# A change to a kernel

A Trainium2 kernel in raw Bass for eight cores. Each change is traced through the code before it is run; then its result is given, and at the end why.

## The inputs

From the reference program:

~~~python
D_MODEL = 2048
BATCH = 1
SEQ = 512
DEPTH = 1
DEC_BATCH = 8
DEC_SEQ = 16
PAST_LEN = 1024
CHUNK = 64
HEAD_DIM = 128
H_FOX = 8
H_BAND = 8
W_FOX = H_FOX * HEAD_DIM
W_BAND = H_BAND * HEAD_DIM
LEFT_CHUNKS = 8
BAND_CHUNKS = LEFT_CHUNKS + 1
BAND_WINDOW = LEFT_CHUNKS * CHUNK
REL_MAX = 128
Q_BLOCK = 128
N_KEYS = 128
N_EXPERTS = N_KEYS * N_KEYS
PEER_HEADS = 8
PEER_TOPK = 16
PEER_QDIM = 256
PEER_HALF = PEER_QDIM // 2
PEER_BLOCK = 128
EPS = 1e-6
FORGET_BIAS = 3.0
ADA_SCALE = 0.5
C_IN = 3 * W_FOX + H_FOX + 3 * W_BAND + 2 * D_MODEL
kernel_name = 'fox_band_peer_adaln_streaming_step'
_drawn_inputs = setup_inputs
def setup_inputs(seed: int = 0) -> dict:
    key = jax.random.key(seed)
    ks = jax.random.split(key, 24)
    nrm = lambda k, shape, s: jax.random.normal(k, shape, jnp.float32) * s
    band_len = min(BAND_WINDOW, PAST_LEN)
    return {
        'x_prompt': nrm(ks[0], (BATCH, SEQ, D_MODEL), 1.0),
        'x_sample': nrm(ks[1], (DEC_BATCH, DEC_SEQ, D_MODEL), 1.0),
        'c_prompt': nrm(ks[2], (BATCH, D_MODEL), 1.0),
        'c_sample': nrm(ks[3], (DEC_BATCH, D_MODEL), 1.0),
        'cache_fox_k': nrm(ks[4], (DEPTH, DEC_BATCH, PAST_LEN, H_FOX, HEAD_DIM), 1.0),
        'cache_fox_v': nrm(ks[5], (DEPTH, DEC_BATCH, PAST_LEN, H_FOX, HEAD_DIM), 1.0),
        'cache_fox_logf': jax.nn.log_sigmoid(FORGET_BIAS + nrm(ks[6], (DEPTH, DEC_BATCH, PAST_LEN, H_FOX), 1.0)),
        'cache_band_k': nrm(ks[7], (DEPTH, DEC_BATCH, band_len, H_BAND, HEAD_DIM), 1.0),
        'cache_band_v': nrm(ks[8], (DEPTH, DEC_BATCH, band_len, H_BAND, HEAD_DIM), 1.0),
        'w_ada': nrm(ks[9], (DEPTH, D_MODEL, 6 * D_MODEL), ADA_SCALE * D_MODEL ** -0.5),
        'b_ada': nrm(ks[10], (DEPTH, 6 * D_MODEL), 0.01),
        'norm_mix': 1.0 + nrm(ks[11], (DEPTH, D_MODEL), 0.01),
        'norm_ffn': 1.0 + nrm(ks[12], (DEPTH, D_MODEL), 0.01),
        'w_in': nrm(ks[13], (DEPTH, D_MODEL, C_IN), D_MODEL ** -0.5),
        'b_forget': FORGET_BIAS + nrm(ks[14], (DEPTH, H_FOX), 0.5),
        'rel_bias': nrm(ks[15], (DEPTH, H_BAND, 2 * REL_MAX + 1), 0.5),
        'w_branch_fox': nrm(ks[16], (DEPTH, W_FOX, D_MODEL), W_FOX ** -0.5),
        'w_branch_band': nrm(ks[17], (DEPTH, W_BAND, D_MODEL), W_BAND ** -0.5),
        'w_out': nrm(ks[18], (DEPTH, D_MODEL, D_MODEL), D_MODEL ** -0.5),
        'w_query': nrm(ks[19], (DEPTH, D_MODEL, PEER_HEADS * PEER_QDIM), D_MODEL ** -0.5),
        'sub_keys': nrm(ks[20], (DEPTH, PEER_HEADS, 2, N_KEYS, PEER_HALF), PEER_HALF ** -0.5),
        'expert_u': nrm(ks[21], (DEPTH, N_EXPERTS, D_MODEL), D_MODEL ** -0.5),
        'expert_v': nrm(ks[22], (DEPTH, N_EXPERTS, D_MODEL), 1.0),
        'norm_final': 1.0 + nrm(ks[23], (D_MODEL,), 0.01),
    }
def setup_inputs(seed=0):
    import zlib
    import numpy as np
    out = dict(_drawn_inputs(seed))
    spreads = {}
    factors = {'cache_fox_logf': 13.344,
     'cache_band_k': 2.686,
     'norm_mix': 5.972,
     'norm_ffn': 11.108,
     'rel_bias': 2.801,
     'norm_final': 33.128}
    for name, (base, spread) in spreads.items():
        noise = np.random.default_rng([zlib.crc32(name.encode()), seed]).standard_normal(out[name].shape)
        drawn = base * np.exp(spread * noise) if base else spread * noise
        out[name] = __import__('jax').numpy.asarray(drawn.astype(out[name].dtype))
    for name, factor in factors.items():
        out[name] = (out[name] * factor).astype(out[name].dtype)
    return out
~~~

## The kernel

This version passes the check below. Parts that the changes do not touch are left out, as marked.

~~~python
from contextlib import ExitStack
import numpy as np
import concourse.bass as bass
from concourse import mybir
F32 = mybir.dt.float32
F32R = mybir.dt.float32r
U32 = mybir.dt.uint32
ALU = mybir.AluOpType
ACT = mybir.ActivationFunctionType
AX = mybir.AxisListType
P = 128
CORES = 8
D = 2048
DC = D // P
TP = 512
NB, TS = 8, 16
CH = TP // CORES
OWN = TS + CH
T = TS + TP
# ... lines 20 to 26 left out
WIDE = 512
NBLK = D // WIDE
# ... lines 29 to 35 left out
ADA_FIRST = 2 * NBLK
ADA_LATE = ADA_BLOCKS - 2
ADA_ORDER = [half * NBLK + j for j in range(NBLK) for half in (1, 0)] + list(range(ADA_FIRST, ADA_BLOCKS))
CHUNKS = DC // NBLK
PARTS = 4
# ... lines 41 to 46 stand in the diff
class Chip:
    def __init__(self, nc, ctx):
        self.nc, self.ctx = nc, ctx
# ... lines 50 to 55 left out
        self.full_at = []
    def sb(self, name, shape, dt=F32, ctx=None):
        return (ctx or self.ctx).enter_context(self.nc.sbuf_tensor(name, shape, dt))
    def sem(self, name):
        return self.nc.alloc_semaphore(name=name)
# ... lines 61 to 73 left out
    def full_slot(self, dve):
        u = self.emptied
        self.emptied += 1
        dve.wait_ge(*self.full_at[u])
        return self.slot(u)
class WeightStream:
    def __init__(self, c, plan):
        self.c, self.plan = c, plan
        self.raw = c.sb("weight_raw", [P, RAW, TILE])
        self.hi = [c.sb(f"weight_hi{s}", [P, TILE], F32R) for s in range(SPLIT)]
        self.lo = [c.sb(f"weight_lo{s}", [P, TILE], F32R) for s in range(SPLIT)]
        self.loaded = [c.sem(f"weight_loaded{s}") for s in range(RAW)]
        self.rounded = c.sem("weight_rounded")
        self.divided = {who: c.sem(f"weight_divided_{who}") for who in ("pool", "dve")}
        self.split_used, self.whole_used = c.sem("weight_split_used"), c.sem("weight_whole_used")
        self.count = []
        self.cut = []
        seen = {"whole": 0, "split": 0, "pool": 0, "dve": 0}
        for kind, _ in plan:
            both = "whole" if kind == "whole" else "split"
            self.count.append(seen[both])
            self.cut.append(seen[kind])
# ... lines 96 to 103 stand in the diff
            if n >= RAW:
                before = n - RAW
                kind = self.plan[before][0]
                if kind == "whole":
                    sp.wait_ge(self.whole_used, self.count[before] + 1)
                else:
                    sp.wait_ge(self.divided[kind], self.cut[before] + 1)
# ... lines 111 to 145 stand in the diff
    k = {n: c.sb(f"const_{n}", list(inp[n].shape)) for n in names}
    at = 0
# ... lines 148 to 151 left out
class Ada:
    def __init__(self, c, ws, k):
        self.c, self.ws, self.k = c, ws, k
# ... lines 155 to 161 left out
    def multiply_tile(self, pe, n, i):
# ... lines 163 to 171 left out
        mm.then_inc(self.ws.whole_used, 1)
# ... lines 173 to 175 left out
    def copy(self, dve, n):
        dve.wait_ge(self.ws.whole_used, self.last_tile[n] + 1)
        if n >= 2:
            dve.wait_ge(*self.c.full_at[self.turned_slot[n - 2]])
        dve.tensor_copy(self.rows[n % 2][:], self.c.bank(4 + n % 2)).then_inc(self.rows_ready, 1)
    def turn(self, pe, n):
        c = self.c
        a, _ = c.take_slot(pe)
# ... lines 184 to 197 left out
        a, _ = c.full_slot(dve)
# ... lines 199 to 211 left out
    def store(self, act, n, read):
        m = n - ADA_FIRST
        act.wait_ge(self.c.out_read, read)
        act.dma_start(self.dram[m], self.staged[:]).then_inc(self.stored, 16)
# ... lines 216 to 222 stand in the diff
        chunk, at = i * KPT + kk, slice(kk * WIDE, (kk + 1) * WIDE)
        pe.matmul(out, x_hi(chunk), w_hi[:, at], start=(chunk == 0), stop=False, skip_group_check=True)
        pe.matmul(out, x_hi(chunk), w_lo[:, at], start=False, stop=False, skip_group_check=True)
        mm = pe.matmul(out, x_lo(chunk), w_hi[:, at], start=False, stop=(chunk == tiles * KPT - 1), skip_group_check=True)
    mm.then_inc(ws.split_used, 1)
def whole_product(ws, pe, out, x, tiles):
    for i in range(tiles):
        w = ws.next_whole(pe)
        for kk in range(KPT):
            chunk = i * KPT + kk
# ... lines 233 to 239 stand in the diff
        w_hi, w_lo = ws.next_split(pe)
        for kk in range(kt):
            chunk, at = i * kt + kk, slice(kk * P, (kk + 1) * P)
            for j, (w, x) in enumerate(((w_hi, x_hi), (w_hi, x_lo), (w_lo, x_hi))):
                for h in range(2):
# ... lines 245 to 251 stand in the diff
    for e in range(2):
        out = c.take_slot(pe)
        for i in range(CHUNKS):
            chunk, at = j * CHUNKS + i, slice((e * CHUNKS + i) * P, (e * CHUNKS + i + 1) * P)
            for way, (w, x) in enumerate(((w_hi, x_hi), (w_hi, x_lo), (w_lo, x_hi))):
                for h in range(2):
                    mm = pe.matmul(out[h][:, 0:HALF], w[:, at], x[:, chunk, h * HALF:(h + 1) * HALF],
                                   start=(i == 0 and way == 0), stop=(i == CHUNKS - 1 and way == 2))
        if e == 0:
            mm.then_inc(c.out_ready, 1)
# ... lines 262 to 268 stand in the diff
    parts = [(j, u) for j in range(NBLK - 1) for u in range(PARTS)]
    for tile in range(ADA_FIRST * WIDE_TILES):
        n, i = divmod(tile, WIDE_TILES)
        steps.append(("ada", n, i))
        if i == 0 and n:
            steps.append(("ada_turn", n - 1))
# ... lines 275 to 280 left out
    ada = [(n, i) for n in range(ADA_FIRST, ADA_LATE) for i in range(WIDE_TILES)]
    gate = [(g, i) for g in range(2 * NBLK) for i in range(WIDE_TILES)]
    turns, stores = [], []
    def some_ada(count):
# ... lines 285 to 290 left out
        for n, i in ada[:count]:
            steps.append(("ada", n, i))
            if i == WIDE_TILES - 1:
                turns.append(n)
        del ada[:count]
    def some_gate(count):
        for g, i in gate[:count]:
            steps.append(("gate", g, i))
            if i == WIDE_TILES - 1:
                stores.append(("gate_store", g))
# ... lines 301 to 307 stand in the diff
    for p in range(2, 2 * PAIRS):
        for m in range(4):
            steps.append(("kv", p, m))
# ... lines 311 to 317 left out
            if m == 3:
                stores.append(("kv_store", p))
            steps.append((("scores", "turn_v", "turn", "values")[m], p - 1))
# ... lines 321 to 327 stand in the diff
    for step in (("scores", last), ("turn_v", last), ("turn", last), ("s_scores", 1), ("values", last), ("s_vrows", 1),
                 ("s_turn", 1), ("s_values", 1), ("s_back", 1)):
        steps.append(step)
        some_ada(0)
        some_gate(3)
    some_ada(0)
    return steps
# ... lines 335 to 340 stand in the diff
    past = (PAST, BW)
    with ExitStack() as tmp:
        sb = lambda name, shape, dt=F32: c.sb(name, shape, dt, tmp)
        with ExitStack() as before:
            x = c.sb("x_features", [P, DC, T], F32, before)
        xm_hi, xm_lo = (sb(f"xm_{n}", [P, DC, T], F32R) for n in ("hi", "lo"))
        mult = sb("x_mult", [P, DC, 2])
# ... lines 348 to 350 left out
        value = shared[:, 0:4 * T].rearrange("p (b t) -> p b t", t=T)
# ... lines 352 to 366 left out
        rstd = sb("x_rstd", [P, T])
        lg = rstd[0:H, :]
        z, mn, ex = lg, s_prob[0:H, 0:T], s_prob[0:H, T:2 * T]
# ... lines 370 to 372 left out
        (scored, maxed, exped, recip, probed, f_step, f_act, zeroed, past_in, s_bias_in, logf_stored, pad_ready) = (
            c.sem(n) for n in ("scored", "maxed", "exped", "recip", "probed", "forget_step", "forget_act", "q_pad_zeroed",
# ... lines 375 to 382 stand in the diff
        gate_read, gate_full = c.sem("gate_read"), {}
        gate_stored = c.sem("gate_stored")
        bias_in = [c.sem(f"band_bias_in{b}") for b in range(2)]
        kv_stored = [c.sem(f"kv_stored{b}") for b in range(2)]
# ... lines 387 to 412 stand in the diff
                            pool.tensor_tensor(xm_lo[:, i, :], value[:, i % 4, :], xm_hi[:, i, :].bitcast(F32),
                                               ALU.subtract).then_inc(lo_pool, 1)
                    elif step == ("part", NBLK - 1, PARTS - 1):
# ... lines 416 to 421 stand in the diff
                own = lambda buf: lambda i: buf[:, i, 0:OWN]
# ... lines 423 to 429 stand in the diff
                    mm.then_inc(summed, 1)
                c.full_at.append((summed, DC))
                pe.wait_ge(ada.cond_ready, 1)
                for step in steps:
                    name = step[0]
                    if name == "part":
                        j, u = step[1], step[2]
                        if u == 0:
                            pe.wait_ge(lo_pool, (j + 1) * CHUNKS // 2)
                            pe.wait_ge(lo_dve, (j + 1) * CHUNKS // 2)
# ... lines 440 to 472 left out
                    elif name == "gate":
                        g, i = step[1], step[2]
                        if i == 0 and g:
# ... lines 476 to 482 stand in the diff
                            kv_slot[step[1]] = c.filled
                    elif name == "ada":
                        if step[2] == 0 and steps.index(step) > steps.index(("s_scores", 0)):
                            pe.wait_ge(exped, place[("s_scores", 0)] + 1)
                        ada.multiply_tile(pe, step[1], step[2])
# ... lines 488 to 515 left out
                    elif name == "turn":
                        p = step[1]
                        a, _ = c.take_slot(pe)
                        pe.wait_ge(probed, place[("scores", p)] + 1)
# ... lines 520 to 534 left out
                    elif name == "s_scores":
# ... lines 536 to 538 left out
                        pe.wait_ge(ada.rows_ready, sum(s[0] == "ada" for s in steps[:steps.index(step)]) // WIDE_TILES)
# ... lines 540 to 549 left out
                        for j in range(nbk):
                            for odd in range(2):
                                for gh in range(2):
# ... lines 553 to 558 left out
                                    mm.then_inc(ws.whole_used, 1)
# ... lines 560 to 578 left out
                    elif name == "s_turn":
# ... lines 580 to 582 left out
                        pe.wait_ge(probed, place[("s_scores", r)] + 1)
# ... lines 584 to 591 left out
                    elif name == "s_values":
# ... lines 593 to 596 left out
                        for n, t in enumerate([nk, *range(nk)]):
                            tile = v_rows if t == nk else ws.next_whole(pe)
                            for g in range(PAIRS):
                                pair, both = slice(g * PW, (g + 1) * PW), slice(2 * g * HD, 2 * (g + 1) * HD)
                                lhs = s_prob_t[0:TS, nk, pair] if t == nk else s_prob_t[:, t, pair]
                                mm = pe.matmul(a[pair, 0:2 * HD], lhs, tile[:, both], start=(n == 0), stop=(n == nk),
# ... lines 603 to 609 stand in the diff
                        pe.wait_ge(c.out_read, probs["o", step[1]])
                        for odd in range(2):
# ... lines 612 to 614 left out
            @block.scalar
            def _(act):
# ... lines 617 to 639 stand in the diff
                            act.wait_ge(normed_ready, i + 1)
                            if i >= 4:
                                act.wait_ge(*lo_done[i - 4])
                            act.activation(value[:, i % 4, TS:T], x[:, i, TS:T], ACT.Identity, scale=mult[:, i, 0:1],
# ... lines 644 to 649 stand in the diff
                            act.dma_start(bias[:, b, :], inp["band_bias"][b]).then_inc(bias_in[b], 16)
                    elif name == "forget":
# ... lines 652 to 662 left out
                    elif name == "scores":
# ... lines 664 to 666 left out
                        if step[1] == PAIRS - 1:
                            act.wait_ge(exped, i + 1)
                            act.dma_start(k["mask"][:], inp["band_mask"]).then_inc(mask_in, 16)
                        elif PAIRS <= step[1] < 2 * PAIRS - 2:
                            b = step[1] % 2
                            act.dma_start(bias[:, b, :], inp["band_bias"][step[1] - PAIRS + 2]).then_inc(bias_in[b], 16)
                        elif step[1] == 2 * PAIRS - 1:
                            act.dma_start(s_bias[:, 0:L[1]], inp["sample_bias"]).then_inc(s_bias_in, 16)
# ... lines 675 to 687 left out
                act.wait_ge(ada.stored, 16 * (ADA_LATE - ADA_FIRST))
                act.wait_ge(logf_stored, 16)
            @block.vector
            def _(dve):
                def read(op):
                    op.then_inc(c.out_read, 1)
                def softmax(i, scores, p_out):
# ... lines 695 to 697 left out
                    dve.tensor_reduce(stat[:, 0:1], scores, AX.X, ALU.max, negate=True).then_inc(maxed, 1)
                    dve.wait_ge(exped, i + 1)
# ... lines 700 to 705 stand in the diff
                    op = dve.tensor_scalar(rstd[:, h * HALF:(h + 1) * HALF], sums[h][:, 0:HALF], 1.0 / D, EPS,
                                           ALU.mult, ALU.add)
                op.then_inc(var, 1)
                dve.wait_ge(var, 1)
                dve.sem_inc(c.out_read, 1)
# ... lines 711 to 722 stand in the diff
                        group = slice(j * CHUNKS, (j + 1) * CHUNKS)
                        dve.wait_ge(c.out_read, c.emptied)
                        dve.scalar_tensor_tensor(out=mult[:, group, :], in0=ada.features[:, DC + j * CHUNKS:DC + (j + 1) * CHUNKS, :],
                                                 scalar=1.0, in1=k["norm_mix"][:, group].unsqueeze(2).broadcast_to([P, CHUNKS, 2]),
                                                 op0=ALU.add, op1=ALU.mult).then_inc(mult_ready, 1)
                        for i in range(j * CHUNKS, (j + 1) * CHUNKS):
                            dve.wait_ge(affine, i + 1)
                            dve.tensor_copy(xm_hi[:, i, :], value[:, i % 4, :]).then_inc(hi, 1)
                            if i % 2:
                                dve.wait_ge(hi, i + 1)
                                dve.tensor_tensor(xm_lo[:, i, :], value[:, i % 4, :], xm_hi[:, i, :].bitcast(F32),
                                                  ALU.subtract).then_inc(lo_dve, 1)
                    elif name == "part":
                        j, u = step[1], step[2]
                        if j:
                            dve.wait_ge(c.out_read, emptied["part", j - 1, u])
# ... lines 739 to 753 left out
                    elif name == "forget":
# ... lines 755 to 757 left out
                        dve.tensor_scalar(z[:, HALF:T], b[0:H, 0:HALF], k["b_forget"][:], None, ALU.add).then_inc(f_step, 1)
                        dve.wait_ge(f_step, 1)
                        dve.sem_inc(c.out_read, 1)
                        dve.tensor_scalar(mn, z[:], 0.0, None, ALU.min).then_inc(f_step, 1)
# ... lines 762 to 774 stand in the diff
                    elif name == "forget_turn":
                        a, _ = c.full_slot(dve)
# ... lines 777 to 787 left out
                    elif name == "gate" and step[2] == WIDE_TILES - 1:
                        g = step[1]
                        dve.wait_ge(ws.split_used, gate_full[g])
# ... lines 791 to 793 left out
                    elif name == "kv":
# ... lines 795 to 801 left out
                        read(dve.tensor_copy(kv[:, p % 2, m, HALF:T], b[:, 0:HALF]))
                    elif name == "ada" and step[2] == WIDE_TILES - 1:
# ... lines 804 to 809 stand in the diff
                        slot = c.full_slot(dve)
                        for a in range(2):
                            op = dve.tensor_copy(v_tok[:, a].rearrange("p t d -> p (t d)"), slot[a])
                        read(op)
                    elif name == "turn":
                        a, _ = c.full_slot(dve)
                        read(dve.tensor_copy(prob_t[:].rearrange("p t q -> p (t q)"), a))
                    elif name == "values":
# ... lines 818 to 828 stand in the diff
                        dve.tensor_copy(v_rows[:, 0:512], a[0:TS, :])
                        read(dve.tensor_copy(v_rows[:, 512:1024], b[0:TS, :]))
                    elif name == "s_turn":
# ... lines 832 to 849 left out
def third_stage(c, inp, ws, ada, k, y_t, gate_rows, x_own, idx_t, gate_t, x_norm, ada_rows):
    nc = c.nc
    with ExitStack() as tmp:
# ... lines 853 to 856 left out
        part = square[:, 0:2 * WIDE].rearrange("t (b n) -> t b n", n=WIDE)
# ... lines 858 to 877 left out
        sem = {n: c.sem(f"third_{n}") for n in ("gated", "scaled", "x2", "squares", "root", "xn", "modulated", "shifted", "step", "exp", "found")}
        end = len(ws.plan)
        first_query = c.emptied + 2 * NBLK + 2 + NBLK + 2
        def query_slot(eng, n, which):
            u = first_query + 3 * n + which
            eng.wait_ge(*c.full_at[u])
            return c.slot(u)[0]
        ada.late = ada_rows
        with nc.Block() as block:
            @block.sync
            def _(sp):
# ... lines 889 to 891 left out
                sp.dma_start(x_own[:], inp["x_own"]).then_inc(small_in, 16)
                early = ADA_LATE - ADA_FIRST
                sp.dma_start(ada_rows[:, 0:early * WIDE].rearrange("t (n c) -> t n c", c=WIDE),
                             ada.dram[0:early].rearrange("n t c -> t n c")).then_inc(ada_in, 16)
                sp.dma_start(gain[:], inp["norm_ffn"].broadcast_to([OWN, D])).then_inc(small_in, 16)
                sp.dma_start(keys[:], inp["sub_keys"]).then_inc(small_in, 16)
# ... lines 898 to 953 left out
            def _(act):
# ... lines 955 to 962 left out
                act.activation(col[:, 1:2], col[:, 1:2], ACT.Sqrt).then_inc(sem["root"], 1)
# ... lines 964 to 979 left out
            def _(dve):
# ... lines 981 to 989 left out
                for g in range(2 * NBLK):
# ... lines 991 to 995 left out
                    else:
                        dve.tensor_tensor(part[:, g % 2], a[0:OWN, :], sig[:, r, at], ALU.mult).then_inc(sem["scaled"], 1)
# ... lines 998 to 1002 left out
                for n in range(NBLK):
# ... lines 1004 to 1007 left out
                    dve.tensor_tensor(x_own[:, at], x_own[:, at], part[:, n % 2], ALU.add).then_inc(sem["x2"], 1)
                scale_at = slice(2 * D, 3 * D)
                dve.scalar_tensor_tensor(out=gain[:], in0=ada_rows[:, scale_at], scalar=1.0, in1=gain[:],
                                         op0=ALU.add, op1=ALU.mult).then_inc(sem["scaled"], 1)
# ... lines 1012 to 1014 left out
                dve.tensor_scalar(col[:, 1:2], col[:, 0:1], 1.0 / D, EPS, ALU.mult, ALU.add).then_inc(sem["xn"], 1)
                dve.wait_ge(sem["root"], 1)
                dve.reciprocal(col[:, 2:3], col[:, 1:2]).then_inc(sem["xn"], 1)
                dve.wait_ge(sem["xn"], 2)
                for first in range(0, NBLK, 2):
                    blocks = [slice(n * WIDE, (n + 1) * WIDE) for n in (first, first + 1)]
                    for at in blocks:
                        dve.scalar_tensor_tensor(out=x_norm[:, at], in0=x_own[:, at], scalar=col[:, 2:3], in1=gain[:, at],
                                                 op0=ALU.mult, op1=ALU.mult).then_inc(sem["xn"], 1)
# ... lines 1024 to 1030 left out
                    op.then_inc(sem["step"], 1)
                    done[0] += 1
                    dve.wait_ge(sem["step"], done[0])
                def retrieve(n):
# ... lines 1035 to 1072 left out
                    dve.tensor_tensor(best[:, hs], best[:, hs], most[:, hs, :].broadcast_to([OWN, 2, TOPK]),
                                      ALU.subtract).then_inc(sem["shifted"], 1)
# ... lines 1075 to 1085 left out
                dve.scalar_tensor_tensor(out=found[:, 0, :], in0=found[:, 0, :], scalar=float(NKEY), in1=found[:, 1, :],
                                         op0=ALU.mult, op1=ALU.add).then_inc(sem["found"], 1)
# ... lines 1088 to 1092 left out
                dve.tensor_tensor(chosen[:, 2], best[:], total[:, 1].unsqueeze(2).broadcast_to([OWN, H, TOPK]),
                                  ALU.mult).then_inc(sem["found"], 1)
# ... lines 1095 to 1100 left out
def expert_stage(c, inp, ws, ada_rows, k, x_own, idx_t, gate_t, x_norm, y_out):
    nc = c.nc
    with ExitStack() as tmp:
        sb = lambda name, shape, dt=F32: c.sb(name, shape, dt, tmp)
        rows = sb("expert_rows", [P, RING, D])
        x_hi, x_lo = (sb(f"token_{n}", [P, D], F32R) for n in ("hi", "lo"))
# ... lines 1107 to 1115 left out
        (cleared, x_split, picked, spread, dotted, zeroed, gelu, gated, widened, summed, copied, joined, added, done, square_done, root, stored) = (
            c.sem(f"expert_{n}") for n in ("cleared", "x_split", "picked", "spread", "dotted", "zeroed", "gelu", "gated", "widened", "summed",
                                            "copied", "joined", "added", "done", "square", "root", "stored"))
        with nc.Block() as block:
            @block.sync
            def _(sp):
                sp.dma_start(gain, inp["norm_final"].broadcast_to([OWN, D])).then_inc(gain_in, 16)
                for i, half in enumerate((slice(0, D // 2), slice(D // 2, D))):
                    sp.wait_ge(done, 4 + i)
                    sp.dma_start(y_out[:, half], x_norm[:, half]).then_inc(stored, 16)
                sp.wait_ge(stored, 32)
            @block.gpsimd
            def _(pool):
                for buf in (x_hi, x_lo):
                    pool.memset(buf[:].bitcast(F32), 0.0).then_inc(cleared, 1)
                for i in range(2 * OWN):
                    if i >= RING:
# ... lines 1133 to 1135 left out
                        else:
                            pool.wait_ge(summed, before - OWN + 1)
# ... lines 1138 to 1143 left out
            def _(pe):
# ... lines 1145 to 1157 left out
                for t in range(OWN):
# ... lines 1159 to 1165 left out
                    mm.then_inc(summed, 1)
# ... lines 1167 to 1171 left out
            def _(act):
# ... lines 1173 to 1180 left out
                for n in range(NBLK):
                    act.wait_ge(added, n + 1)
                    at = slice(n * WIDE, (n + 1) * WIDE)
                    act.activation(square[:, at], x_own[:, at], ACT.Square, accum_out=col[:, 3 + n:4 + n]).then_inc(square_done, 1)
                act.wait_ge(done, 2)
                act.activation(col[:, 1:2], col[:, 1:2], ACT.Sqrt).then_inc(root, 1)
            @block.vector
            def _(dve):
                dve.wait_ge(x_split, 1)
                dve.tensor_tensor(x_lo[0:OWN, :], x_norm[:], x_hi[0:OWN, :].bitcast(F32), ALU.subtract).then_inc(x_split, 1)
# ... lines 1191 to 1198 left out
                dve.tensor_tensor(weight[:], weight[:], gate_t[:], ALU.mult).then_inc(gated, 1)
# ... lines 1200 to 1206 left out
                dve.wait_ge(summed, OWN)
# ... lines 1208 to 1210 left out
                for n, at in enumerate(blocks):
                    dve.wait_ge(joined, n + 1)
                    dve.tensor_tensor(square[:, at], c.bank(4 + n)[0:OWN, :], ada_rows[:, 3 * D + n * WIDE:3 * D + (n + 1) * WIDE],
                                      ALU.mult).then_inc(copied, 1)
# ... lines 1215 to 1219 left out
                dve.tensor_scalar(col[:, 1:2], col[:, 0:1], 1.0 / D, EPS, ALU.mult, ALU.add).then_inc(done, 1)
                dve.wait_ge(root, 1)
# ... lines 1222 to 1224 left out
                for half in (slice(0, D // 2), slice(D // 2, D)):
                    dve.scalar_tensor_tensor(out=x_norm[:, half], in0=x_own[:, half], scalar=col[:, 2:3], in1=gain[:, half],
                                             op0=ALU.mult, op1=ALU.mult).then_inc(done, 1)
# ... lines 1228 to 1230 left out
def build(nc, inp, proj, logf, y_out):
    with ExitStack() as ctx:
        c = Chip(nc, ctx)
        plan, counts, last_tile, whole = [], {}, {}, 0
        source = {"forget": ("w_forget", "pool"), "query": ("w_query_in", "dve"), "kv": ("w_kv", "pool"),
                  "part": ("w_kv_first", "pool"), "ada": ("w_ada", "whole"), "gate": ("w_gate", "dve")}
        for step in mix_schedule():
# ... lines 1238 to 1242 left out
                plan += [("whole", tiles[i]) for i in range(n)]
                whole += n
                continue
            array, kind = source[step[0]]
            if step[0] == "ada":
                plan.append((kind, inp[array][ADA_ORDER[step[1]] * WIDE_TILES + step[2]]))
                whole += 1
                last_tile[step[1]] = whole - 1
                continue
# ... lines 1252 to 1257 stand in the diff
            whole += inp[array].shape[0]
        for n in range(ADA_LATE, ADA_BLOCKS):
            plan += [("whole", inp["w_ada"][n * WIDE_TILES + i]) for i in range(WIDE_TILES)]
            whole += WIDE_TILES
            last_tile[n] = whole - 1
        k = load_consts(c, inp, CONSTS)
        ws = WeightStream(c, plan)
        ws.mix_from = mix_from
        ada = Ada(c, ws, k)
        ada.last_tile, ada.turned_slot = last_tile, {}
# ... lines 1268 to 1282 left out
def shared_layout(a):
# ... lines 1284 to 1288 left out
    part = {"fq": w_in[:, 0:w], "fk": w_in[:, w:2 * w], "fv": w_in[:, 2 * w:f0], "bq": w_in[:, f1:f1 + w],
# ... lines 1290 to 1334 left out
def core_layout(a, core):
# ... lines 1336 to 1345 left out
    for n, length in (("fox", PAST), ("band", BW)):
        key, val = a[f"cache_{n}_k"][0][core], a[f"cache_{n}_v"][0][core]
        caches[f"{n}_k"] = np.ascontiguousarray(key.reshape(length // 512, 512, 2, 2, 2, HD).transpose(
            0, 4, 2, 5, 3, 1)).reshape(-1, P, TILE)
# ... lines 1350 to 1356 stand in the diff
        "mask": np.concatenate([fox_mask, fox_mask]), "band_mask": np.ascontiguousarray(band_mask),
        "cum_mask": np.ascontiguousarray(cum.reshape(TP // P, P, TP).transpose(1, 0, 2)),
        "band_bias": np.ascontiguousarray(a["rel_bias"][0][:, np.clip(d, -REL, REL) + REL].reshape(PAIRS, P, TP)),
    }
def kernel(**inputs):
# ... lines 1362 to 1367 left out
    inp = {n[3:]: nc.dram_tensor(n, v.shape, mybir.dt.from_np(v.dtype), kind="ExternalInput").ap()
# ... lines 1369 to 1383 left out
~~~

## The check

Each version is built for the chip and then run in the instruction-level simulator with its race detector on. The run must end, and the outputs must be finite and agree with the reference within bounds. A version can fail by a data race, a semaphore race, a deadlock, NaN or inf, wrong values, a read of memory that it has not written, or a refusal by the build. The simulator fills memory that was never written with NaN and refuses most reads of bytes that still belong to an earlier tile. The race detector takes semaphore waits and drains, with what follows from them, as order. Queue order serves between TensorE's matmuls and transposes, except in the row-tile case below; on another engine it does not order a compute instruction's write after an earlier compute instruction's read, whatever the distance. It also counts as data races, when nothing orders them, two engines on one PSUM bank and 32-partition quadrant, reads included; two matmuls from different row tiles of one tiling mode into one bank and quadrant; and two Pool instructions in which different Q7 cores both read or both write the same 16 partitions, the cores being counted from each operand's start partition. A wait on an engine's compute instruction covers its earlier compute instructions. Most reads of SBUF or PSUM bytes last written under another tensor's name are refused, padding included.

## Change 1, to the kernel above

~~~diff
--- before.py
+++ after.py
@@ -41,6 +41,7 @@
 TILE = 1024
 KPT = TILE // WIDE
 RAW, SPLIT = 8, 3
+AHEAD = 3
 RING = 6
 GROUPS = 4
 PER_GROUP = OWN // GROUPS
@@ -96,8 +97,15 @@
             seen[both] += 1
             if kind != "whole":
                 seen[kind] += 1
-        self.issued = self.cut_hi = self.at = 0
+        self.split_at = [n for n, (kind, _) in enumerate(plan) if kind != "whole"]
+        self.whole_at = [n for n, (kind, _) in enumerate(plan) if kind == "whole"]
+        self.issued = self.cut_hi = self.used_split = self.used_whole = 0
         self.cut_lo = {"pool": 0, "dve": 0}
+    def ready_splits(self, wholes, splits, extra, reach):
+        until = splits
+        while until < min(splits + extra, len(self.split_at)) and self.split_at[until] < wholes + splits + reach:
+            until += 1
+        return until
     def load(self, sp, until):
         while self.issued < min(until, len(self.plan)):
             n = self.issued
@@ -111,35 +119,33 @@
             sp.dma_start(self.raw[:, n % RAW], self.plan[n][1]).then_inc(self.loaded[n % RAW], 16)
             self.issued += 1
     def round(self, act, until):
-        while self.cut_hi < min(until, len(self.plan)):
-            n = self.cut_hi
+        while self.cut_hi < until:
+            j = self.cut_hi
+            n = self.split_at[j]
             self.cut_hi += 1
-            if self.plan[n][0] == "whole":
-                continue
-            j = self.count[n]
             act.wait_ge(self.loaded[n % RAW], 16 * (n // RAW + 1))
             if j >= SPLIT:
                 act.wait_ge(self.split_used, j - SPLIT + 1)
             act.activation(self.hi[j % SPLIT][:], self.raw[:, n % RAW], ACT.Copy).then_inc(self.rounded, 1)
     def subtract(self, eng, who, until):
-        while self.cut_lo[who] < min(until, len(self.plan)):
-            n = self.cut_lo[who]
+        while self.cut_lo[who] < until:
+            j = self.cut_lo[who]
+            n = self.split_at[j]
             self.cut_lo[who] += 1
             if self.plan[n][0] != who:
                 continue
-            j = self.count[n]
             eng.wait_ge(self.rounded, j + 1)
             eng.tensor_tensor(self.lo[j % SPLIT][:], self.raw[:, n % RAW], self.hi[j % SPLIT][:].bitcast(F32),
                               ALU.subtract).then_inc(self.divided[who], 1)
     def next_split(self, pe):
-        n = self.at
-        j = self.count[n]
-        self.at += 1
+        j = self.used_split
+        n = self.split_at[j]
+        self.used_split += 1
         pe.wait_ge(self.divided[self.plan[n][0]], self.cut[n] + 1)
         return self.hi[j % SPLIT], self.lo[j % SPLIT]
     def next_whole(self, pe):
-        n = self.at
-        self.at += 1
+        n = self.whole_at[self.used_whole]
+        self.used_whole += 1
         pe.wait_ge(self.loaded[n % RAW], 16 * (n // RAW + 1))
         return self.raw[:, n % RAW]
 def load_consts(c, inp, names):
@@ -216,7 +222,7 @@
 def wide_product(ws, pe, out, x_hi, x_lo, tiles):
     for i in range(tiles):
         wide_tile(ws, pe, out, x_hi, x_lo, i, tiles)
-    ws.c.full_at.append((ws.split_used, ws.count[ws.at - 1] + 1))
+    ws.c.full_at.append((ws.split_used, ws.used_split))
 def wide_tile(ws, pe, out, x_hi, x_lo, i, tiles):
     w_hi, w_lo = ws.next_split(pe)
     for kk in range(KPT):
@@ -233,7 +239,7 @@
             mm = pe.matmul(out, x(chunk), w[:, kk * WIDE:(kk + 1) * WIDE], start=(chunk == 0),
                            stop=(chunk == tiles * KPT - 1), skip_group_check=True)
         mm.then_inc(ws.whole_used, 1)
-    ws.c.full_at.append((ws.whole_used, ws.count[ws.at - 1] + 1))
+    ws.c.full_at.append((ws.whole_used, ws.used_whole))
 def narrow_product(ws, pe, out, x_hi, x_lo):
     kt = TILE // P
     for i in range(DC // kt):
@@ -245,7 +251,7 @@
                     mm = pe.matmul(out[h][:, 0:HALF], w[:, at], x[:, chunk, h * HALF:(h + 1) * HALF],
                                    start=(chunk == 0 and j == 0), stop=(chunk == DC - 1 and j == 2))
         mm.then_inc(ws.split_used, 1)
-    ws.c.full_at.append((ws.split_used, ws.count[ws.at - 1] + 1))
+    ws.c.full_at.append((ws.split_used, ws.used_split))
 def part_product(ws, pe, j, x_hi, x_lo):
     c = ws.c
     w_hi, w_lo = ws.next_split(pe)
@@ -262,7 +268,7 @@
             c.count_fill()
         else:
             mm.then_inc(ws.split_used, 1)
-            c.full_at.append((ws.split_used, ws.count[ws.at - 1] + 1))
+            c.full_at.append((ws.split_used, ws.used_split))
 WIDE_TILES = DC // KPT
 def mix_schedule():
     steps = []
@@ -301,7 +307,7 @@
         del gate[:count]
     stores += [("kv_store", 0), ("kv_store", 1)]
     for step in (("forget",), ("query", 0), ("forget_turn",), ("query", 1), ("forget_sum",), ("scores", 0), ("query", 2),
-                 ("turn_v", 0), ("turn", 0), ("query", 3), ("values", 0)):
+                 ("turn_v", 0), ("turn", 0), ("query", 3), ("values", 0), ("pad", 0)):
         steps.append(step)
         if step[0] == "query":
             some_ada(6)
@@ -321,7 +327,7 @@
             if p == PAIRS + 1:
                 steps.append((("s_scores", "s_vrows", "s_turn", "s_values")[m], 0))
             if p == PAIRS + 2 and m == 0:
-                steps.append(("s_back", 0))
+                steps += [("s_back", 0), ("pad", 1)]
     some_ada(len(ada))
     some_ada(0)
     last = 2 * PAIRS - 1
@@ -335,6 +341,30 @@
 def tiles_of_step(step):
     return {"forget": 2, "query": WIDE_TILES, "kv": 2, "ada": 1, "gate": 1, "part": 1}.get(
         step[0], (8, 4)[step[1]] if step[0] in ("s_scores", "s_values") else 0)
+def earlier_splits(plan):
+    moved = []
+    for tile in plan:
+        at = len(moved)
+        if tile[0] != "whole":
+            while at and len(moved) - at < AHEAD and moved[at - 1][0] == "whole":
+                at -= 1
+        moved.insert(at, tile)
+    return moved
+def split_limits(ws, steps):
+    wholes = splits = 0
+    mixing = False
+    limits = {}
+    for step in steps:
+        n = tiles_of_step(step)
+        if step[0] in ("ada", "s_scores", "s_values"):
+            wholes += n
+        else:
+            splits += n
+        mixing = mixing or step == ("part", NBLK - 1, 0)
+        limits[step] = (ws.ready_splits(wholes, splits, SPLIT, RAW) if mixing else
+                        ws.ready_splits(wholes, splits, SPLIT - 1, RAW // 2),
+                        ws.ready_splits(wholes, splits, SPLIT - 1, RAW))
+    return limits
 def mix_stage(c, inp, ws, ada, k, y_t, gate_rows, proj, logf_out):
     nc = c.nc
     steps = mix_schedule()
@@ -375,8 +405,9 @@
                                "forget_past_in", "sample_bias_in", "logf_stored", "q_pad_ready"))
         first_in, cond_in, later_in = c.sem("first_in"), c.sem("cond_in"), c.sem("later_in")
         x_in = [c.sem(f"x_in{q}") for q in range(4)]
-        (squared, summed, var, root, inverse, mult_ready, normed_ready, affine, hi, lo_pool, lo_dve) = (
-            c.sem(f"norm1_{n}") for n in ("squared", "summed", "var", "root", "inverse", "mult", "normed", "affine", "hi", "lo_pool", "lo_dve"))
+        squared = {who: c.sem(f"norm1_squared_{who}") for who in ("act", "dve")}
+        (summed, var, root, inverse, mult_ready, normed_ready, affine, hi, lo_pool, lo_dve) = (
+            c.sem(f"norm1_{n}") for n in ("summed", "var", "root", "inverse", "mult", "normed", "affine", "hi", "lo_pool", "lo_dve"))
         lo_done = [(lo_pool, i // 2 + 1) if i % 2 == 0 else (lo_dve, i // 2 + 1) for i in range(DC)]
         new_ready = c.sem("kv_new_ready")
         cum_in, mask_in = c.sem("cum_mask_in"), c.sem("band_mask_in")
@@ -387,26 +418,23 @@
         L = [n + TS for n in past]
         emptied, u = {}, c.emptied + 1
         for step in steps:
-            u += {"ada": 0, "gate": 0, "norm": 0, "part": 2, "query": 2, "s_turn": 2, "scores": 0, "s_scores": 0, "kv_store": 0, "ada_store": 0, "gate_store": 0}.get(step[0], 1)
+            u += {"ada": 0, "gate": 0, "norm": 0, "pad": 0, "part": 2, "query": 2, "s_turn": 2, "scores": 0, "s_scores": 0, "kv_store": 0, "ada_store": 0, "gate_store": 0}.get(step[0], 1)
             emptied[step] = u
         kv_read = {p: emptied[("part", NBLK - 1, 2 * p + 1) if p < 2 else ("kv", p, 3)] for p in range(2 * PAIRS)}
         attended = [s for s in steps if s[0] in ("scores", "s_scores")]
         place = {s: i for i, s in enumerate(attended)}
         head = lambda p, a: (p // PAIRS, 2 * (p % PAIRS) + a)
+        limits = split_limits(ws, steps)
         with nc.Block() as block:
             @block.sync
             def _(sp):
                 sp.dma_start(k["cond"][:], inp["cond"]).then_inc(cond_in, 16)
                 for q in range(4):
-                    sp.dma_start(x[:, 4 * q:4 * q + 4, :],
-                                 inp["x_features"][4 * q:4 * q + 4].rearrange("k p t -> p k t")).then_inc(x_in[q], 16)
+                    sp.dma_start(x[:, 4 * q:4 * q + 4, :], inp["x_features"][:, 4 * q:4 * q + 4, :]).then_inc(x_in[q], 16)
                 ws.load(sp, ws.mix_from + RAW)
             @block.gpsimd
             def _(pool):
-                at = 0
                 for step in steps:
-                    at += tiles_of_step(step)
-                    ws.subtract(pool, "pool", min(at + 2, ws.mix_from))
                     if step[0] == "norm":
                         for i in range(step[1] * CHUNKS, (step[1] + 1) * CHUNKS, 2):
                             pool.wait_ge(hi, i + 1)
@@ -416,6 +444,7 @@
                         pool.wait_ge(lo_dve, DC // 2)
                         pool.wait_ge(lo_pool, DC // 2)
                         pool.memset(q_pad, 0.0).then_inc(zeroed, 1)
+                    ws.subtract(pool, "pool", limits[step][0])
             @block.tensor
             def _(pe):
                 kv_slot, probs, part_slot = {}, {}, {}
@@ -423,7 +452,7 @@
                 pe.wait_ge(first_in, 16)
                 sums = c.take_slot(pe)
                 for i in range(DC):
-                    pe.wait_ge(squared, i + 1)
+                    pe.wait_ge(squared["dve" if i % 2 else "act"], i // 2 + 1)
                     for h in range(2):
                         mm = pe.matmul(sums[h][:, 0:HALF], k["ones"][:], value[:, i % 4, h * HALF:(h + 1) * HALF],
                                        start=(i == 0), stop=(i == DC - 1))
@@ -476,7 +505,7 @@
                             pe.wait_ge(gate_read, g)
                         wide_tile(ws, pe, c.bank(7)[0:OWN, :], own(xm_hi), own(xm_lo), i, WIDE_TILES)
                         if i == WIDE_TILES - 1:
-                            gate_full[g] = ws.count[ws.at - 1] + 1
+                            gate_full[g] = ws.used_split
                     elif name == "kv":
                         narrow_product(ws, pe, c.take_slot(pe), xm_hi, xm_lo)
                         if step[2] == 3:
@@ -603,7 +632,7 @@
                                                skip_group_check=True)
                             if t < nk:
                                 mm.then_inc(ws.whole_used, 1)
-                        c.full_at.append((ws.whole_used, ws.count[ws.at - 1] + 1))
+                        c.full_at.append((ws.whole_used, ws.used_whole))
                         probs["o", r] = c.filled
                     elif name == "s_back":
                         a, _ = c.take_slot(pe)
@@ -617,23 +646,22 @@
                 act.dma_start(k["first"][:], inp["first"]).then_inc(first_in, 16)
                 act.wait_ge(cond_in, 16)
                 act.activation(ada.cond_act[:], k["cond"][:], ACT.Silu).then_inc(ada.cond_ready, 1)
-                for i in range(DC):
+                for i in range(0, DC, 2):
                     if i % 4 == 0:
                         act.wait_ge(x_in[i // 4], 16)
                     if i >= 4:
                         act.wait_ge(summed, i - 3)
-                    act.activation(value[:, i % 4, :], x[:, i, :], ACT.Square).then_inc(squared, 1)
+                    act.activation(value[:, i % 4, :], x[:, i, :], ACT.Square).then_inc(squared["act"], 1)
                 act.wait_ge(var, 1)
                 act.activation(rstd[:], rstd[:], ACT.Sqrt).then_inc(root, 1)
                 for name in LATER:
                     act.dma_start(k[name][:], inp[name]).then_inc(later_in, 16)
                 act.dma_start(past_rows[:, 0:PAST], inp["cache_logf"]).then_inc(past_in, 16)
                 act.dma_start(cum[:], inp["cum_mask"]).then_inc(cum_in, 16)
-                at = 0
                 for step in steps:
-                    at += tiles_of_step(step)
-                    ws.round(act, min(at + SPLIT, ws.mix_from))
                     name = step[0]
+                    if name != "norm":
+                        ws.round(act, limits[step][0])
                     if name == "norm":
                         act.wait_ge(mult_ready, step[1] + 1)
                         for i in range(step[1] * CHUNKS, (step[1] + 1) * CHUNKS):
@@ -644,6 +672,7 @@
                                            bias=ada.features[:, i, 0:1])
                             act.activation(value[:, i % 4, 0:TS], x[:, i, 0:TS], ACT.Identity, scale=mult[:, i, 1:2],
                                            bias=ada.features[:, i, 1:2]).then_inc(affine, 1)
+                        ws.round(act, limits[step][0])
                     elif name == "forget_sum":
                         act.wait_ge(c.out_read, emptied[step])
                         for b in range(2):
@@ -700,6 +729,12 @@
                     dve.reciprocal(stat[:, 2:3], stat[:, 1:2]).then_inc(recip, 1)
                     dve.wait_ge(recip, i + 1)
                     dve.tensor_scalar(p_out, p_out, stat[:, 2:3], None, ALU.mult).then_inc(probed, 1)
+                for i in range(1, DC, 2):
+                    if i % 4 == 1:
+                        dve.wait_ge(x_in[i // 4], 16)
+                    if i >= 4:
+                        dve.wait_ge(summed, i - 3)
+                    dve.tensor_tensor(value[:, i % 4, :], x[:, i, :], x[:, i, :], ALU.mult).then_inc(squared["dve"], 1)
                 dve.wait_ge(first_in, 16)
                 sums = c.full_slot(dve)
                 for h in range(2):
@@ -711,12 +746,8 @@
                 dve.wait_ge(root, 1)
                 dve.reciprocal(rstd[:], rstd[:]).then_inc(inverse, 1)
                 dve.wait_ge(inverse, 1)
-                for i in range(DC):
-                    dve.tensor_tensor(x[:, i, :], x[:, i, :], rstd[:], ALU.mult).then_inc(normed_ready, 1)
-                at = 0
                 for step in steps:
-                    at += tiles_of_step(step)
-                    ws.subtract(dve, "dve", min(at + 2, ws.mix_from))
+                    ws.subtract(dve, "dve", limits[step][1])
                     name = step[0]
                     if name == "norm":
                         j = step[1]
@@ -762,13 +793,11 @@
                         dve.tensor_scalar(ex, z[:], 0.0, None, ALU.max).then_inc(f_step, 1)
                         dve.wait_ge(f_step, 3)
                         dve.tensor_tensor(ex, mn, ex, ALU.subtract).then_inc(f_step, 1)
-                        ws.subtract(dve, "dve", at + 3)
                         dve.wait_ge(f_act, 2)
                         dve.wait_ge(past_in, 16)
                         dve.tensor_tensor(lg, mn, lg, ALU.subtract).then_inc(f_step, 1)
                         dve.wait_ge(f_step, 5)
                         dve.tensor_copy(past_rows[:, PAST:PAST + TS], lg[:, 0:TS]).then_inc(f_step, 1)
-                        ws.subtract(dve, "dve", at + 5)
                         dve.wait_ge(f_step, 6)
                         dve.tensor_tensor_scan(past_rows[:], k["ones"][0:H, 0:1].broadcast_to([H, PAST + TS]), past_rows[:], 0.0,
                                                ALU.mult, ALU.subtract).then_inc(f_step, 1)
@@ -804,6 +833,9 @@
                         ada.copy(dve, step[1])
                     elif name == "ada_turn":
                         ada.keep(dve, step[1])
+                        if step[1] < ADA_FIRST and step[1] % 2 == 0:
+                            for i in range(step[1] // 2 * CHUNKS, (step[1] // 2 + 1) * CHUNKS):
+                                dve.tensor_tensor(x[:, i, :], x[:, i, :], rstd[:], ALU.mult).then_inc(normed_ready, 1)
                     elif name == "scores":
                         softmax(place[step], c.bank(6), prob[:])
                     elif name == "turn_v":
@@ -818,11 +850,13 @@
                         r, h0 = head(step[1], 0)
                         a, _ = c.full_slot(dve)
                         read(dve.tensor_copy(y_t[:, r, h0:h0 + 2, TS:OWN], a[:, 0:2 * CH].rearrange("p (a t) -> p a t", t=CH)))
-                    elif name == "s_scores":
+                    elif name == "pad":
                         r = step[1]
                         dve.wait_ge(zeroed, 1)
                         dve.wait_ge(c.out_read, c.emptied)
                         dve.tensor_copy(q_pad[:, :, 0:TS], q_t[:, r * H:(r + 1) * H, 0:TS]).then_inc(pad_ready, 1)
+                    elif name == "s_scores":
+                        r = step[1]
                         softmax(place[step], c.bank(4, 3)[:, 0:L[r]], s_prob[:, 0:L[r]])
                     elif name == "s_vrows":
                         a, b = c.full_slot(dve)
@@ -1252,6 +1286,7 @@
             at = counts.get(step[0], 0)
             plan += [(kind, inp[array][at + i]) for i in range(n)]
             counts[step[0]] = at + n
+        plan = earlier_splits(plan)
         mix_from = len(plan)
         for array in ("w_branch", "w_out", "w_peer_query"):
             plan += [("whole", inp[array][i]) for i in range(inp[array].shape[0])]
@@ -1350,7 +1385,7 @@
         caches[f"{n}_v"] = np.ascontiguousarray(val.reshape(length // P, P, H * HD))
     return {
         **caches,
-        "x_features": np.ascontiguousarray(x.T.reshape(DC, P, T)),
+        "x_features": np.ascontiguousarray(x.T.reshape(DC, P, T).transpose(1, 0, 2)),
         "x_own": np.ascontiguousarray(x[:OWN]),
         "cond": np.pad(cond.T.reshape(DC, P, 2).transpose(1, 0, 2), ((0, 0), (0, 0), (0, QUAD - 2))),
         "cache_logf": np.ascontiguousarray(a["cache_fox_logf"][0][core].T),
~~~

### Trace

1. Hunks in order.
   - `AHEAD = 3` is added. `WeightStream` gets `split_at`, `whole_at`, `used_split`, `used_whole` and `ready_splits`.
   - `round`, `subtract`, `next_split` and `next_whole` index by split or whole ordinal.
   - `full_at` and `gate_full` use the new counters.
   - `pad` steps are added. `s_scores` loses its `q_pad` copy to them.
   - `earlier_splits` reorders the plan; `split_limits` bounds the splitting.
   - `squared` becomes two semaphores. ACT squares even chunks, DVE odd ones.
   - `x_features` is laid out `[P, DC, T]`.
   - `subtract` on Pool moves behind the step body, and so does `round` for a norm on ACT.
   - The `x * rstd` loop moves into even `ada_turn` steps. Two inner `subtract` calls in `forget` go.

2. Squares. ACT takes i = 0, 2, .., 14 into `value` slots 0 and 2; DVE takes 1, 3, .., 15 into slots 1 and 3. Can a slot be overwritten while TensorE still reads it? DVE at i=5 waits `summed` 2, which covers the matmuls of i=0 and 1, so slot 1 is free. At i=15 it waits 12, covering i=11, the last user of slot 3. TensorE at i=15 waits `squared["dve"]` 8, the eighth odd chunk. The `x_in` waits fall at i=1, 5, 9, 13 on DVE and 0, 4, 8, 12 on ACT, each covering two chunks of its quarter. This closes.

3. Late normalisation. `ada_turn` 0, 2, 4, 6 multiply chunks 0-3, 4-7, 8-11, 12-15, so `normed_ready` still rises in chunk order. Is the in-place write of `x` ordered after the square's reads? ACT's reads precede its `root` increment, for which DVE waits; DVE's own reads precede `full_slot`, where `summed` reaching 16 follows TensorE's wait on `squared["dve"]`. `rstd` is covered by `inverse`. ACT in `norm` waits `normed_ready` i+1. This closes on those waits.

4. Layout. `inp["x_features"][:, 4*q:4*q+4, :]` is `[128, 4, T]`, matching the transposed array and the destination. `pad` has an entry of 0 in the slot count; its copy waits `zeroed` and the emptied slots, and TensorE's use is behind `pad_ready` in lines left out.

5. `earlier_splits`, by hand. For each split, `at` starts at `len(moved)` and steps back over at most three wholes. With `[W0 W1 W2]` and split S0: at goes 3, 2, 1, 0, giving `[S0 W0 W1 W2]`. With S1: at starts at 4, goes to 1, and `moved[0]` is a split, giving `[S0 S1 W0 W1 W2]`. The bound `len(moved) - at < AHEAD` is measured from the current tail, so it limits how many wholes one split jumps. It does not limit how many splits jump one whole. Three trailing wholes stay at the tail for as long as splits arrive.

6. How long is a run of splits? `WIDE_TILES` = 16 / 2 = 8, and the first loop has `ADA_FIRST * WIDE_TILES` = 8 * 8 = 64 ada wholes. The next printed tile steps are `("forget",)` with 2 tiles and `("query", 0)` with 8. The first `some_ada(6)` follows `query` 0. The four `("part", 3, u)` steps, one tile each, are not in `parts`, which uses `range(NBLK - 1)`; they need the last norm, hence the last ada turn, so they belong after the 64 wholes. Their exact lines (275 to 280) are left out. The run is at least 10 splits, and 14 by that dependence.

7. Resulting plan. Call the last three wholes Wa, Wb, Wc and the run S(s), S(s+1), ... Any earlier part is inserted before the three tail wholes as well, so it does not break up the tail. With 14 splits and S(s) at position p, the splits fill p to p+13 and Wa, Wb, Wc stand at p+14, p+15, p+16. TensorE still consumes in step order: Wa, Wb, Wc, then S(s). `next_whole` waits for the load of `whole_at[61]` = p+14 for Wa.

8. Can SP issue that load? `load` is sequential; load n waits on tile n-8. For n = p+14, tile p+6 is S(s+6), a split, so the wait is `divided[kind] >= cut + 1`. `divided` for S(s+6) needs it rounded. `round` for split j runs `act.wait_ge(self.split_used, j - SPLIT + 1)`: for j = s+6 that is `split_used >= s+4`, meaning that splits s through s+3 have been consumed. TensorE consumes S(s) only after Wa.
   - Before S(s) is consumed, `split_used` is at most s, so ACT can round only up to j = s+2 (wait value s).
   - So only positions through p+2 are divided, and loads reach at most p+10.
   - Wa at p+14 is never loaded.

9. Does the shorter count of 10 escape? Then the wholes stand at p+10, p+11, p+12. Load p+10 needs S(s+2) divided, which the three-deep `hi` ring would allow. Load p+11 needs S(s+3), whose round waits `split_used >= s+1`, so S(s) must be consumed. S(s) comes after Wb and Wc in step order. Wb therefore still waits for ever.

10. Might `split_limits` or other queues release it? `ready_splits` can only stop ACT earlier: before mixing, its limit is `SPLIT - 1` = 2 extra splits and a reach of 4 positions. Once ACT comes to the last `norm`, it waits `mult_ready` from DVE, which follows the ada turn that needs Wc. DVE in turn waits at `ada.copy` for `whole_used`, `last_tile[n] + 1`. Nothing else increments `split_used`; only TensorE's matmuls do. SP's queue holds no later load that could bypass the wait. The cycle is: Wa (or Wb) load → `divided` → `rounded` → `split_used` → TensorE behind that whole.

11. Later runs, such as `query` with 8 splits after `some_ada(6)`, push their trailing wholes back in the same way, but are reached later. The counters `used_split` and `used_whole` agree with the old `count + 1`, because the order within each kind is preserved.

12. Weighing. The moved normalisation, split squares and layout close on printed waits. The reordering lets an unbounded run of splits stand before three wholes that TensorE needs first, while the raw ring holds eight tiles and the split ring three. This depends on counts, not on timing, and is met before any output is written. The forecast is a run that stops with SP waiting on a `divided` semaphore, ACT and DVE on their norm and ada waits, and TensorE on a `weight_loaded` semaphore. The omitted schedule lines leave a small doubt.

Verdict before the run: it deadlocks (chance of passing: 7 in 100).

### Result

The version deadlocked.

~~~text
DeadlockException: Deadlock detected!
simulate(): machine quiescent with 36 timeline(s) still parked — deadlock:
  core 0 I-1741: parked on SemWait { wait: SyncWait { sync_type: semaphore, id: 109, ant_name: Some("weight_loaded7"), wait_mode: sem_ge_imm, wait_value: Some(176), wait_reg: None }, receive_overhead_ns: 29 }
  core 0 I-214: parked on SemWait { wait: SyncWait { sync_type: semaphore, id: 111, ant_name: Some("weight_divided_pool"), wait_mode: sem_ge_imm, wait_value: Some(14), wait_reg: None }, receive_overhead_ns: 0 }
  core 0 I-6224: parked on SemWait { wait: SyncWait { sync_type: semaphore, id: 143, ant_name: Some("norm1_mult"), wait_mode: sem_ge_imm, wait_value: Some(4), wait_reg: None }, receive_overhead_ns: 4 }
  core 0 I-6972: parked on SemWait { wait: SyncWait { sync_type: semaphore, id: 114, ant_name: Some("weight_whole_used"), wait_mode: sem_ge_imm, wait_value: Some(64), wait_reg: None }, receive_overhead_ns: 11 }
  core 0 I-830: parked on SemWait { wait: SyncWait { sync_type: semaphore, id: 146, ant_name: Some("norm1_hi"), wait_mode: sem_ge_imm, wait_value: Some(13), wait_reg: None }, receive_overhead_ns: 35 }
[cut]
~~~

## Trying a fix

Steps 5 to 8 found this: `weight_loaded7` at 176 is tile 87, their p+14 for Wa with p = 73, and `weight_divided_pool` at 14 is split 13 at position 74, which holds load 82. `weight_whole_used` 64 and `norm1_mult` 4 follow. The message is cut. A repair must bound how many splits pass one whole.

~~~diff
--- before.py
+++ after.py
@@ -343,11 +343,13 @@
         step[0], (8, 4)[step[1]] if step[0] in ("s_scores", "s_values") else 0)
 def earlier_splits(plan):
-    moved = []
+    moved, passed = [], []
     for tile in plan:
         at = len(moved)
         if tile[0] != "whole":
-            while at and len(moved) - at < AHEAD and moved[at - 1][0] == "whole":
+            while at and len(moved) - at < AHEAD and moved[at - 1][0] == "whole" and passed[at - 1] < AHEAD:
                 at -= 1
+                passed[at] += 1
         moved.insert(at, tile)
+        passed.insert(at, 0)
     return moved
 def split_limits(ws, steps):
~~~

A whole now stands at most three places later than its use and a split at most three earlier. A load waits on the tile eight back, whose use then lies at least two tiles earlier, so TensorE never waits on a tile behind itself. Order within each kind stays, and so do the counters. The risk is in what the deadlock hid: the wider reach in `split_limits`, the `pad` steps and the left-out waits, which no run has yet reached. Chance of passing: 72 in 100.

The patched version passed the check.

The pass confirms the bound in `earlier_splits`: a run of splits no longer pushes a whole ever further back. It cures the fault and adds no wait. Given up is part of the reordering: the fourth and later splits of a run stay behind the wholes. The try's p = 73 rests on left-out schedule lines; 74 and 87 hold without it. The other hunks were not tested alone, and the patched version was not run on a chip.

## Why change 1 failed

The rule that decides the case is the code's: loads are issued in plan order through eight raw slots, and TensorE consumes in step order. The tile eight places before a whole must therefore be releasable before TensorE has used that whole. Before the change the plan stood in step order, so that tile had always been used earlier. A chip would likely hang too: the Trainium skill's page on debugging hangs names unsatisfiable semaphore waits as a cause; not run.

The trace in hindsight. The forecast was right, and steps 5 to 8 decided it.

Step 10's cycle, "`divided` → `rounded` → `split_used`", is a true dependency, but not the one at which the run stopped. ACT is likely the one parked on `norm1_mult` 4, not on `split_used`. The 14th split (j = 13) needs `split_used` of 11, but before that norm `split_limits` lets ACT round only 13 splits, so it had not come to that wait. Step 12's "ACT and DVE on their norm and ada waits" matches the message, as does SP on a `divided` semaphore.

Steps 4, 6 and 7 rested partly on left-out lines. The 14 of steps 6 and 7 is likely two short: with 64 wholes and 12 splits counted before the last norm, `split_limits` would have let ACT and Pool finish the 14th split. The stop there points to 11 splits counted before that norm, the 11th of them already behind the 64 wholes in step order, and so to a run of 16 that begins at 71. Step 8's argument holds for the longer run, and Wa stands at 87 either way.

The patched version passed with the split squares, the moved normalisation, the layout and the `pad` steps in it, which agrees with steps 2 to 4. Step 11's later runs were met only with the bound in place.

To carry over. When a change reorders a prefetch stream that feeds two consumers in a fixed step order, bound how many tiles of one kind may pass each tile of the other, and compare that with the ring depths; a limit per moved tile does not bound the total.
